# FFN up-projection weight mixing moved from VectorE to GPSIMD, interleaved there with the squaring of the hidden units

A Trainium2 kernel in raw Bass, reviewed for correctness before it was run.

## The reference

~~~python
import jax, jax.numpy as jnp
from jax import lax
import numpy as np
D_MODEL = 2048
BATCH = 1
SEQ = 256
DEPTH = 2
CHUNK = 64
N_MIXERS = 2
N_A = (DEPTH + N_MIXERS - 1) // N_MIXERS
N_B = DEPTH // N_MIXERS
NORM_EPS = 1e-6
SGU_BLOCK = 128
SGU_WIDTH = 2 * D_MODEL
SGU_GROUPS = 16
SGU_GROUP_DIM = SGU_WIDTH // SGU_GROUPS
MLA_HEADS = 16
Q_LORA_RANK = 448
KV_LORA_RANK = 512
QK_NOPE_DIM = 128
QK_ROPE_DIM = 64
V_HEAD_DIM = 128
MLA_WIDTH = MLA_HEADS * V_HEAD_DIM
ROPE_THETA = 10000.0
Q_BLOCK = 128
def rms_norm(x, g):
    xf = x.astype(jnp.float32)
    y = xf * lax.rsqrt(jnp.mean(xf * xf, axis=-1, keepdims=True) + NORM_EPS)
    return (y * g.astype(jnp.float32)).astype(x.dtype)
def layer_norm(x, g):
    xf = x.astype(jnp.float32)
    mu = jnp.mean(xf, axis=-1, keepdims=True)
    var = jnp.mean(jnp.square(xf - mu), axis=-1, keepdims=True)
    return ((xf - mu) * lax.rsqrt(var + NORM_EPS) * g.astype(jnp.float32)).astype(x.dtype)
def apply_rope(x, cos, sin):
    xf = x.astype(jnp.float32)
    x1, x2 = jnp.split(xf, 2, axis=-1)
    return jnp.concatenate([x1 * cos - x2 * sin, x1 * sin + x2 * cos], axis=-1).astype(x.dtype)
def sgu_mixer(h, w_in, norm_g, w_s, b_s, w_out):
    B, S, _ = h.shape
    u, v, z = jnp.split(h @ w_in, 3, axis=-1)
    u = jax.nn.gelu(u, approximate=False)
    v = layer_norm(jax.nn.gelu(v, approximate=False), norm_g)
    t_chunk = jnp.arange(SGU_BLOCK) // CHUNK
    mask = (t_chunk[None, :] <= t_chunk[:, None]).astype(w_s.dtype)
    w = w_s * mask[None]
    vb = v.reshape(B, S // SGU_BLOCK, SGU_BLOCK, SGU_GROUPS, SGU_GROUP_DIM)
    vm = jnp.einsum('gts,bnsgc->bntgc', w, vb) + b_s.T[:, :, None]
    y = u * vm.reshape(B, S, SGU_WIDTH) * jax.nn.silu(z)
    return y @ w_out
def chunk_causal_attention(q_nope, q_rope, k_nope, k_rope, v):
    B, S, H, _ = q_nope.shape
    nqb = S // Q_BLOCK
    scale = (QK_NOPE_DIM + QK_ROPE_DIM) ** -0.5
    k_chunk = jnp.arange(S) // CHUNK
    def to_blocks(t):
        return jnp.moveaxis(t.reshape(B, nqb, Q_BLOCK, *t.shape[2:]), 1, 0)
    def one_block(args):
        idx, qn, qr = args
        s = (jnp.einsum('bqhd,bkhd->bhqk', qn, k_nope)
             + jnp.einsum('bqhd,bkd->bhqk', qr, k_rope)).astype(jnp.float32) * scale
        q_chunk = (idx * Q_BLOCK + jnp.arange(Q_BLOCK)) // CHUNK
        mask = k_chunk[None, :] <= q_chunk[:, None]
        p = jax.nn.softmax(jnp.where(mask, s, -1e30), axis=-1).astype(v.dtype)
        return jnp.einsum('bhqk,bkhd->bqhd', p, v)
    out = lax.map(one_block, (jnp.arange(nqb), to_blocks(q_nope), to_blocks(q_rope)))
    return jnp.moveaxis(out, 0, 1).reshape(B, S, H, V_HEAD_DIM)
def mla_mixer(h, w_in, q_norm_g, kv_norm_g, w_uq, w_ukv, w_out):
    B, S, _ = h.shape
    o1 = Q_LORA_RANK
    o2 = o1 + KV_LORA_RANK
    o3 = o2 + QK_ROPE_DIM
    cq, ckv, k_rope, z = jnp.split(h @ w_in, [o1, o2, o3], axis=-1)
    q = (rms_norm(cq, q_norm_g) @ w_uq).reshape(B, S, MLA_HEADS, QK_NOPE_DIM + QK_ROPE_DIM)
    kv = (rms_norm(ckv, kv_norm_g) @ w_ukv).reshape(B, S, MLA_HEADS, QK_NOPE_DIM + V_HEAD_DIM)
    q_nope, q_rope = q[..., :QK_NOPE_DIM], q[..., QK_NOPE_DIM:]
    k_nope, v = kv[..., :QK_NOPE_DIM], kv[..., QK_NOPE_DIM:]
    pos = jnp.arange(S, dtype=jnp.float32)
    inv_freq = ROPE_THETA ** (-jnp.arange(0, QK_ROPE_DIM, 2, dtype=jnp.float32) / QK_ROPE_DIM)
    ang = pos[:, None] * inv_freq[None, :]
    cos, sin = jnp.cos(ang), jnp.sin(ang)
    q_rope = apply_rope(q_rope, cos[:, None, :], sin[:, None, :])
    k_rope = apply_rope(k_rope, cos, sin)
    o = chunk_causal_attention(q_nope, q_rope, k_nope, k_rope, v)
    y = o.reshape(B, S, MLA_WIDTH) * jax.nn.silu(z)
    return y @ w_out
def first_inputs(seed: int = 0) -> dict:
    key = jax.random.key(seed)
    ks = jax.random.split(key, 17)
    f32 = jnp.float32
    D = D_MODEL
    def nrm(k, shape, s):
        return jax.random.normal(k, shape, f32) * s
    def gain(k, shape):
        return 1.0 + 0.05 * jax.random.normal(k, shape, f32)
    mla_in_cols = Q_LORA_RANK + KV_LORA_RANK + QK_ROPE_DIM + MLA_WIDTH
    return {
        'x': nrm(ks[0], (BATCH, SEQ, D), 1.0),
        'c': nrm(ks[1], (BATCH, D), 1.0),
        'ada_w': nrm(ks[2], (DEPTH, D, 3 * D), 0.5 * D ** -0.5),
        'ada_b': nrm(ks[3], (DEPTH, 3 * D), 0.01),
        'pre_g': gain(ks[4], (DEPTH, D)),
        'post_g': gain(ks[5], (DEPTH, D)),
        'sgu_w_in': nrm(ks[6], (N_A, D, 3 * SGU_WIDTH), D ** -0.5),
        'sgu_norm_g': gain(ks[7], (N_A, SGU_WIDTH)),
        'sgu_w_s': nrm(ks[8], (N_A, SGU_GROUPS, SGU_BLOCK, SGU_BLOCK), SGU_BLOCK ** -0.5),
        'sgu_b_s': gain(ks[9], (N_A, SGU_GROUPS, SGU_BLOCK)),
        'sgu_w_out': nrm(ks[10], (N_A, SGU_WIDTH, D), SGU_WIDTH ** -0.5),
        'mla_w_in': nrm(ks[11], (N_B, D, mla_in_cols), D ** -0.5),
        'mla_q_norm_g': gain(ks[12], (N_B, Q_LORA_RANK)),
        'mla_kv_norm_g': gain(ks[13], (N_B, KV_LORA_RANK)),
        'mla_w_uq': nrm(ks[14], (N_B, Q_LORA_RANK, MLA_HEADS * (QK_NOPE_DIM + QK_ROPE_DIM)), Q_LORA_RANK ** -0.5),
        'mla_w_ukv': nrm(ks[15], (N_B, KV_LORA_RANK, MLA_HEADS * (QK_NOPE_DIM + V_HEAD_DIM)), KV_LORA_RANK ** -0.5),
        'mla_w_out': nrm(ks[16], (N_B, MLA_WIDTH, D), MLA_WIDTH ** -0.5),
    }
def first_block(x, c, ada_w, ada_b, pre_g, post_g, sgu_w_in, sgu_norm_g, sgu_w_s, sgu_b_s, sgu_w_out,
              mla_w_in, mla_q_norm_g, mla_kv_norm_g, mla_w_uq, mla_w_ukv, mla_w_out):
    cond = jax.nn.silu(c)
    for i in range(DEPTH):
        mod = cond @ ada_w[i] + ada_b[i]
        shift, scale, gate = jnp.split(mod, 3, axis=-1)
        h = rms_norm(x, pre_g[i]) * (1 + scale[:, None, :]) + shift[:, None, :]
        j = i // N_MIXERS
        if i % N_MIXERS == 0:
            y = sgu_mixer(h, sgu_w_in[j], sgu_norm_g[j], sgu_w_s[j], sgu_b_s[j], sgu_w_out[j])
        else:
            y = mla_mixer(h, mla_w_in[j], mla_q_norm_g[j], mla_kv_norm_g[j], mla_w_uq[j], mla_w_ukv[j], mla_w_out[j])
        x = x + gate[:, None, :] * rms_norm(y, post_g[i])
    return x
DEPTH_2 = 1
HG_HEADS = 8
HG_KDIM = 128
HG_VDIM = 128
HG_QF = HG_HEADS * HG_KDIM
HG_WIDTH = HG_HEADS * HG_VDIM
HG_CHUNK = 64
AT_HEADS = 16
AT_KV_HEADS = 2
AT_HEAD_DIM = 64
AT_GROUP = AT_HEADS // AT_KV_HEADS
AT_WIDTH = AT_HEADS * AT_HEAD_DIM
AT_KV_WIDTH = AT_KV_HEADS * AT_HEAD_DIM
WINDOW = 128
BLOCK = 128
D_FF = 4 * D_MODEL
EPS = 1e-6
SPLIT_SIZES = (HG_QF, HG_QF, HG_WIDTH, HG_WIDTH, AT_WIDTH, AT_KV_WIDTH, AT_KV_WIDTH, D_MODEL, D_MODEL)
D_IN = sum(SPLIT_SIZES)
def rmsnorm(x, g):
    xf = x.astype(jnp.float32)
    y = xf * lax.rsqrt(jnp.mean(xf * xf, axis=-1, keepdims=True) + EPS)
    return (y * g.astype(jnp.float32)).astype(x.dtype)
def alibi_slopes(n):
    return jnp.asarray(2.0 ** (-8.0 * (np.arange(n, dtype=np.float32) + 1.0) / n), dtype=jnp.float32)
def hgrn2(q, f_logit, i, lb):
    bsz, t_len, _ = q.shape
    n_chunks = t_len // HG_CHUNK
    c = HG_CHUNK
    lb = lb.astype(jnp.float32)
    qf = jax.nn.silu(q.astype(jnp.float32))
    fg = lb + (1.0 - lb) * jax.nn.sigmoid(f_logit.astype(jnp.float32))
    kf = 1.0 - fg
    logf = jnp.log(fg)
    def chunks(a, d):
        return a.reshape(bsz, n_chunks, c, HG_HEADS, d).transpose(0, 1, 3, 2, 4)
    q_c = chunks(qf, HG_KDIM)
    k_c = chunks(kf, HG_KDIM)
    g_c = chunks(logf, HG_KDIM)
    v_c = chunks(i.astype(jnp.float32), HG_VDIM)
    cum = jnp.cumsum(g_c, axis=3)
    ref = cum[:, :, :, c // 2 - 1:c // 2]
    a = jnp.einsum('bnhck,bnhsk->bnhcs', q_c * jnp.exp(cum - ref), k_c * jnp.exp(ref - cum))
    causal = jnp.tril(jnp.ones((c, c), dtype=bool))
    a = jnp.where(causal, a, 0.0)
    o_intra = jnp.einsum('bnhcs,bnhsv->bnhcv', a, v_c)
    last = cum[:, :, :, -1:]
    q_out = q_c * jnp.exp(cum)
    k_state = k_c * jnp.exp(last - cum)
    decay_last = jnp.exp(last[:, :, :, 0, :])
    def step(state, xs):
        qo, ks, vs, dl = xs
        o = jnp.einsum('bhck,bhkv->bhcv', qo, state)
        state = dl[..., None] * state + jnp.einsum('bhck,bhcv->bhkv', ks, vs)
        return state, o
    xs = (jnp.moveaxis(q_out, 1, 0), jnp.moveaxis(k_state, 1, 0),
          jnp.moveaxis(v_c, 1, 0), jnp.moveaxis(decay_last, 1, 0))
    s0 = jnp.zeros((bsz, HG_HEADS, HG_KDIM, HG_VDIM), jnp.float32)
    _, o_inter = lax.scan(step, s0, xs)
    o = o_intra + jnp.moveaxis(o_inter, 0, 1)
    return o.transpose(0, 1, 3, 2, 4).reshape(bsz, t_len, HG_HEADS, HG_VDIM)
def swa_sinks(q, k, v, sinks):
    bsz, t_len = q.shape[0], q.shape[1]
    nb = t_len // BLOCK
    qb = q.reshape(bsz, nb, BLOCK, AT_KV_HEADS, AT_GROUP, AT_HEAD_DIM)
    pad = jnp.zeros((bsz, BLOCK, AT_KV_HEADS, AT_HEAD_DIM), k.dtype)
    def band(a):
        ap = jnp.concatenate([pad, a], axis=1).reshape(bsz, nb + 1, BLOCK, AT_KV_HEADS, AT_HEAD_DIM)
        return jnp.concatenate([ap[:, :-1], ap[:, 1:]], axis=2)
    kb = band(k)
    vb = band(v)
    scale = AT_HEAD_DIM ** -0.5
    s = jnp.einsum('bnqhgd,bnkhd->bnhgqk', qb, kb).astype(jnp.float32) * scale
    qi = jnp.arange(BLOCK)[:, None]
    kj = jnp.arange(2 * BLOCK)[None, :]
    dist = qi + BLOCK - kj
    in_band = (dist >= 0) & (dist < WINDOW)
    blk = jnp.arange(nb)[:, None, None]
    valid = in_band[None] & ((blk > 0) | (kj[None] >= BLOCK))
    slopes = alibi_slopes(AT_HEADS)
    bias = -slopes[:, None, None] * dist.astype(jnp.float32)[None]
    s = s + bias.reshape(AT_KV_HEADS, AT_GROUP, BLOCK, 2 * BLOCK)[None, None]
    s = jnp.where(valid[None, :, None, None], s, -jnp.inf)
    sink = sinks.astype(jnp.float32).reshape(AT_KV_HEADS, AT_GROUP)[None, None, :, :, None, None]
    m = jnp.maximum(jnp.max(s, axis=-1, keepdims=True), sink)
    p = jnp.exp(s - m)
    p = p / (jnp.sum(p, axis=-1, keepdims=True) + jnp.exp(sink - m))
    o = jnp.einsum('bnhgqk,bnkhd->bnqhgd', p.astype(v.dtype), vb)
    return o.reshape(bsz, t_len, AT_WIDTH)
def second_inputs(seed: int = 0) -> dict:
    key = jax.random.key(seed)
    ks = jax.random.split(key, 14)
    f32 = jnp.float32
    L = DEPTH_2
    return {
        "x": jax.random.normal(ks[0], (BATCH, SEQ, D_MODEL), f32),
        "norm_mix": 1.0 + 0.1 * jax.random.normal(ks[1], (L, D_MODEL), f32),
        "w_in": jax.random.normal(ks[2], (L, D_MODEL, D_IN), f32) * D_MODEL ** -0.5,
        "lb_logits": 0.5 * jax.random.normal(ks[3], (L, HG_QF), f32),
        "hg_norm": 1.0 + 0.1 * jax.random.normal(ks[4], (L, HG_VDIM), f32),
        "q_norm": 1.0 + 0.1 * jax.random.normal(ks[5], (L, AT_HEAD_DIM), f32),
        "k_norm": 1.0 + 0.1 * jax.random.normal(ks[6], (L, AT_HEAD_DIM), f32),
        "sinks": 0.5 * jax.random.normal(ks[7], (L, AT_HEADS), f32),
        "w_hg_out": jax.random.normal(ks[8], (L, HG_WIDTH, D_MODEL), f32) * HG_WIDTH ** -0.5,
        "w_at_out": jax.random.normal(ks[9], (L, AT_WIDTH, D_MODEL), f32) * AT_WIDTH ** -0.5,
        "w_out": jax.random.normal(ks[10], (L, D_MODEL, D_MODEL), f32) * D_MODEL ** -0.5,
        "norm_ffn": 1.0 + 0.1 * jax.random.normal(ks[11], (L, D_MODEL), f32),
        "w_up": jax.random.normal(ks[12], (L, D_MODEL, D_FF), f32) * D_MODEL ** -0.5,
        "w_down": jax.random.normal(ks[13], (L, D_FF, D_MODEL), f32) * (0.5 * D_FF ** -0.5),
    }
def second_block(x, norm_mix, w_in, lb_logits, hg_norm, q_norm, k_norm, sinks,
              w_hg_out, w_at_out, w_out, norm_ffn, w_up, w_down):
    bsz, t_len, _ = x.shape
    lbp = jax.nn.softmax(lb_logits.astype(jnp.float32), axis=0)
    lower_bounds = jnp.cumsum(lbp, axis=0) - lbp[0:1]
    offsets = [int(v) for v in np.cumsum(SPLIT_SIZES)[:-1]]
    for l in range(DEPTH_2):
        h = rmsnorm(x, norm_mix[l])
        z = h @ w_in[l]
        hq, hf, hi, hgate, aq, ak, av, g_hg, g_at = jnp.split(z, offsets, axis=-1)
        o_hg = hgrn2(hq, hf, hi, lower_bounds[l]).astype(x.dtype)
        o_hg = rmsnorm(o_hg, hg_norm[l]) * jax.nn.silu(hgate.reshape(bsz, t_len, HG_HEADS, HG_VDIM))
        y_hg = o_hg.reshape(bsz, t_len, HG_WIDTH) @ w_hg_out[l]
        qa = rmsnorm(aq.reshape(bsz, t_len, AT_HEADS, AT_HEAD_DIM), q_norm[l])
        ka = rmsnorm(ak.reshape(bsz, t_len, AT_KV_HEADS, AT_HEAD_DIM), k_norm[l])
        va = av.reshape(bsz, t_len, AT_KV_HEADS, AT_HEAD_DIM)
        y_at = swa_sinks(qa, ka, va, sinks[l]) @ w_at_out[l]
        mixed = jax.nn.sigmoid(g_hg) * y_hg + jax.nn.sigmoid(g_at) * y_at
        x = x + mixed @ w_out[l]
        h2 = rmsnorm(x, norm_ffn[l])
        x = x + jnp.square(jax.nn.relu(h2 @ w_up[l])) @ w_down[l]
    return x
def setup_inputs(seed=0):
    out = dict(first_inputs(seed))
    for name, value in second_inputs(seed + 1).items():
        if name != "x":
            out[name + "_2"] = value
    return out
def reference(
    x, c, ada_w, ada_b, pre_g, post_g, sgu_w_in, sgu_norm_g, sgu_w_s, sgu_b_s, sgu_w_out,
    mla_w_in, mla_q_norm_g, mla_kv_norm_g, mla_w_uq, mla_w_ukv, mla_w_out, norm_mix_2, w_in_2,
    lb_logits_2, hg_norm_2, q_norm_2, k_norm_2, sinks_2, w_hg_out_2, w_at_out_2, w_out_2,
    norm_ffn_2, w_up_2, w_down_2,
):
    x = first_block(
        x, c, ada_w, ada_b, pre_g, post_g, sgu_w_in, sgu_norm_g, sgu_w_s, sgu_b_s, sgu_w_out,
        mla_w_in, mla_q_norm_g, mla_kv_norm_g, mla_w_uq, mla_w_ukv, mla_w_out,
    )
    return second_block(
        x, norm_mix_2, w_in_2, lb_logits_2, hg_norm_2, q_norm_2, k_norm_2, sinks_2, w_hg_out_2,
        w_at_out_2, w_out_2, norm_ffn_2, w_up_2, w_down_2,
    )
_drawn_inputs = setup_inputs
def setup_inputs(seed=0):
    import zlib
    import numpy as np
    out = dict(_drawn_inputs(seed))
    spreads = {}
    factors = {'ada_b': 2.765,
     'sgu_norm_g': 5.411,
     'sgu_b_s': 4.506,
     'mla_q_norm_g': 7.779,
     'mla_kv_norm_g': 3.465,
     'q_norm_2': 3.831,
     'k_norm_2': 5.216,
     'sinks_2': 27.317}
    for name, (base, spread) in spreads.items():
        noise = np.random.default_rng([zlib.crc32(name.encode()), seed]).standard_normal(out[name].shape)
        drawn = base * np.exp(spread * noise) if base else spread * noise
        out[name] = __import__('jax').numpy.asarray(drawn.astype(out[name].dtype))
    for name, factor in factors.items():
        out[name] = (out[name] * factor).astype(out[name].dtype)
    return out
~~~

## The kernel before

This version passed the check below.

Parts that the change does not touch are left out, as marked.

~~~python
from collections import namedtuple
from contextlib import ExitStack, contextmanager
import concourse.bass as bass
import numpy as np
from concourse import mybir
ALU = mybir.AluOpType
ACT = mybir.ActivationFunctionType
F32 = mybir.dt.float32
F32R = mybir.dt.float32r
BF16 = mybir.dt.bfloat16
U32 = mybir.dt.uint32
AX = mybir.AxisListType.X
P = 128
T = 2
S = 256
D = 2048
KT = D // P
W2 = 4096
NB = 512
EPS = 1e-6
RAWS = 4
CHUNKS = 4
CW = 1024
AHEAD = 3
LAND = 80
MLA_SCALE = (128 + 64) ** -0.5
NEG = -1e30
QK_HEADS = ((16, 18), (0, 8), (8, 16))
C_ID, C_TRI, C_ROPE, C_MASK, C_DIST, C_SLOPE, C_END = 0, 128, 256, 512, 896, 1280, 1296
A_C, A_PRE, A_POST, A_MIX, A_FFN, A_KVG, A_ROWS = 0, 16, 48, 80, 96, 112, 116
B_ADA, B_BS, B_QG, B_ROWS = 0, 96, 112, 116
# ... lines 32 to 71 left out
ADA_HEAD = 8
PHASES, PHASE_W, PHASE_A, LAST_A = 4, 12, 8, 4
U_FIRST, U_LAST = 64, 80
FIRST = PHASES * PHASE_W
MIXED, HEADS_W = 128, 137
PARTIAL = 2 * 3 * PHASE_W
STAGED = PARTIAL + 2 * 59
BEFORE_FFN = STAGED - 8 * 8
LAST_BANKS = 0
SPATIAL = (0, 4, 1, 5, 2, 6, 3, 7)
HEADS = 16
HEADS_C = 2 * HEADS_W
# ... lines 84 to 97 left out
PIECES = ((0, 0), (0, 1), (1, 0), (1, 1), (0, 2), (1, 2), (0, 3), (1, 3))
PAIRS = tuple((t, p) for t in range(2) for p in range(4)) + tuple((t, p) for p in range(4, 8) for t in range(2))
TILE_PAIRS = tuple((t, p) for t in range(2) for p in range(8))
# ... lines 101 to 112 left out
FFN_UNITS = tuple(("up", 0, p) for p in range(2)) + tuple(
    (kind, c - (kind == "down"), b) for c in range(1, 5)
    for kind, n_units in ((("up", 2), ("down", 4)) if c < 4 else (("down", 4),)) for b in range(n_units))
PAIR_CHUNKS = (("a", 1), ("p", 0), ("a", 0), ("p", 1), ("a", 0), ("p", 2), ("a", 1), ("p", 3), ("b", 1), ("p", 4), ("b", 0), ("p", 5), ("a", 0),
               ("q", 0), ("q", 1), ("q", 2), ("q", 3), ("q", 4), ("q", 5))
PAIR_SLABS = ("a", "p0", "b", "p1", "p2", "q0", "q1", "q2")
BLOCK_CHUNKS = tuple(("d", k) for k in range(8))
BLOCK_SLABS = ("d0", "d1", "d2", "d3")
FFN_CHUNK = 582
PAIR = len(PAIR_CHUNKS)
MIX_BANKS = ((2, 3, 0, 1), (0, 1, 2, 3))
TURN_AFTER = (6, 10, 14, 17)
# ... lines 125 to 149 left out
FFN_LOADS, FFN_PLACES = ffn_plan()
def build(nc, d, out):
    ctx = ExitStack()
    with ctx:
        def sb(name, shape, dt=F32):
            return ctx.enter_context(nc.sbuf_tensor(name, shape, dt))
        def sem(name):
            return ctx.enter_context(nc.semaphore(name))
# ... lines 158 to 172 left out
        a_hi = ctx.enter_context(nc.sbuf_tensor("a_hi", [P, KT, S], F32R, align_bytes=2 * CW))
        a_lo = ctx.enter_context(nc.sbuf_tensor("a_lo", [P, KT, S], F32R, align_bytes=2 * CW))
        hi = ctx.enter_context(nc.sbuf_tensor("hi", [P, CHUNKS, CW], F32R, align_bytes=2 * CW))
        lo = ctx.enter_context(nc.sbuf_tensor("lo", [P, CHUNKS, CW], F32R, align_bytes=2 * CW))
        x = sb("x", [P, T, D])
        v = sb("v", [P, T, W2])
        with nc.sbuf_tensor("y", [P, T, D], F32) as y:
            pass
        sum_hi = ctx.enter_context(nc.sbuf_tensor("sum_hi", [P, 4, 2, P], F32R))
        sum_lo = ctx.enter_context(nc.sbuf_tensor("sum_lo", [P, 4, 2, P], F32R))
# ... lines 183 to 189 left out
        with nc.sbuf_tensor("ws", [P, 16, P], F32) as ws, nc.sbuf_tensor("wt", [P, 16, P], F32) as wt, \
                nc.sbuf_tensor("gain", [P, W2], F32) as gain:
            xt = gain[:, :].rearrange("p (k s) -> p k s", k=KT)
        with ExitStack() as over:
            def ov(name, shape):
                return over.enter_context(nc.sbuf_tensor(name, shape, F32))
# ... lines 196 to 203 left out
            h_junk = over.enter_context(nc.sbuf_tensor("h_junk", [P, T, P], BF16))
# ... lines 205 to 211 left out
        b_hi = ctx.enter_context(nc.sbuf_tensor("b_hi", [P, KT, S], F32R, align_bytes=2 * CW))
        b_lo = ctx.enter_context(nc.sbuf_tensor("b_lo", [P, KT, S], F32R, align_bytes=2 * CW))
# ... lines 214 to 233 left out
        ps = ctx.enter_context(nc.psum_tensor("ps", [P, 8, NB], F32))
# ... lines 235 to 268 left out
        def load(sp, n, *parts):
            k = n.raw.base % RAWS
            sp.wait_ge(raw_free, n.raw.at(1))
            for place, source, adds in parts:
                sp.dma_start(place(raw[:, k, :]), source).then_inc(landed[k], adds)
            n.raw.base += 1
        def whole(kts=4, width=NB):
            return lambda s: s[:, 0:kts * width].rearrange("p (k n) -> p k n", k=kts)
        def sp_block(sp, n, w, col, k0=0, slabs=4, ada=None, half=0):
            for g in range(slabs):
                load(sp, n, (whole(), kslab(w, k0 + g, col), LAND))
# ... lines 280 to 288 left out
        def _(sp):
# ... lines 290 to 384 left out
            for slot, free, kind, c, b, s in FFN_LOADS:
# ... lines 386 to 390 left out
                else:
                    to, source = whole(), kslab(w_up, 1 + int(s[1]), c * D + b * 2 * NB + (s[0] == "q") * NB)
                sp.dma_start(to(raw[:, slot, :]), source).then_inc(landed[slot], LAND)
            o = out.rearrange("b (t p) n -> p (b t) n", p=P)
            for b in range(3):
                sp.wait_ge(stage_free, 2 + STAGED - 8 + 2 * (b + 1))
                sp.dma_start(o[:, :, b * NB:(b + 1) * NB], x[:, :, b * NB:(b + 1) * NB]).then_inc(stored, 16)
            for t, at in ((0, slice(D - NB, D)), (1, slice(D - NB, D - NB // 2))):
                sp.wait_ge(x_done, t + 1)
                sp.dma_start(o[:, t, at], x[:, t, at]).then_inc(stored, 16)
            sp.wait_ge(stored, 6 * 16)
        def raw_piece(place):
            s = raw[:, place.slot, :]
            if place.half is None:
# ... lines 405 to 408 left out
        def hi_planned(act, q):
            place = FFN_PLACES[q]
            act.wait_ge(landed[place.slot], place.landed)
            if place.item in (2, 4, 6, 12):
                act.wait_ge(w_mixed, 4 * place.pair + (2, 4, 6, 12).index(place.item) + 1)
            act.wait_ge(chunk_used, q + 1)
            nc.scalar.activation(by_rows(hi[:, q % CHUNKS, :]), raw_piece(place), ACT.Copy).then_inc(hi_ready, 1)
        def hi_next(act, n, ahead=AHEAD):
            q = n.chunk.base + ahead
# ... lines 418 to 421 left out
            if n.raw.turn is not None:
                here = n.raw.turn * (LAND // RAWS * n.raw.each) + here
            act.wait_ge(landed[r % RAWS], here)
            act.wait_ge(chunk_used, n.chunk.at(ahead + 1))
            nc.scalar.activation(hi[:, q % CHUNKS, :], raw[:, r % RAWS, q % 2 * CW:(q % 2 + 1) * CW],
# ... lines 427 to 432 left out
        def act_result(act, n, dst, func=ACT.Copy, aset=None, width=NB, normed=False):
# ... lines 434 to 436 left out
            for t in range(T):
                s = n.acc.base // 2 % 2 if aset is None else aset
                if dst is None:
                    act.wait_ge(stage_free, n.stg.at(t + 1))
                to = stage[:, t, :] if dst is None else dst(t)
                nc.scalar.activation(to, ps[:, 2 * s + t, 0:width], func, scale=rstd[:, t:t + 1] if normed else 1.0).then_inc(acc_free, 1)
# ... lines 443 to 468 left out
        def act_block_squares(act, n, src, b):
            act.wait_ge(stage_free, 2 + n.stg.base)
            for t in range(T):
                act.wait_ge(block_sq, n.bsq.at(1))
# ... lines 473 to 475 left out
        def act_pairs_squared(act, n, dst, src, raws=8):
            with turns(act, n, 2, raw=raws, chunk=16, acc=4, stg=0 if dst else 4, bsq=4) as i:
                for b in range(2):
# ... lines 479 to 481 left out
                    for t in range(T):
                        if dst is None:
                            act.wait_ge(stage_free, n.stg.at(t + 1))
                        else:
                            act.wait_ge(acc_free, n.acc.at(3 + t))
# ... lines 487 to 499 left out
        def act_squares(act, n, src, ready=None):
            for t in range(T):
# ... lines 502 to 504 left out
                if n.sq.base or t:
                    act.wait_ge(n_ss, n.sq.base + t)
                nc.scalar.activation(junk[:, 0:one.shape[-1]], one, ACT.Square, accum_out=ss[:, t:t + 1]).then_inc(n_ss, 1)
            n.sq.base += 2
        def act_root(act, n):
# ... lines 510 to 567 left out
        def act_mixed_pair(act, n, c, p, between=None, late=None):
            half, first = c % 2 * D + p * 2 * NB, n.chunk.base
            into = lambda t, second: v[:, t, half + second * NB:half + (second + 1) * NB]
            for s in range(PAIR):
# ... lines 572 to 578 left out
                if s in (13, 14):
                    t = s - 13
                    act.wait_ge(acc_free, n.acc.at(5 + t))
                    if t == 0:
                        act.wait_ge(n_rstd, n.nrm.base)
                    nc.scalar.activation(into(t, 0), into(t, 0), ACT.Relu, scale=rstd[:, t:t + 1]).then_inc(up_relu, 1)
                if between and s in between:
                    between[s]()
# ... lines 587 to 589 left out
            def second_block():
                for t in range(T):
                    act.wait_ge(acc_free, done + t)
                    nc.scalar.activation(into(t, 1), into(t, 1), ACT.Relu, scale=rstd[:, t:t + 1]).then_inc(up_relu, 1)
            return second_block
        @block.scalar
        def _(act):
# ... lines 597 to 627 left out
            def gelu(j):
                for t in range(T):
                    act.wait_ge(stage_free, 2 + PARTIAL - 2 * PHASE_W + 2 * j + t + 1)
                    place = v[:, t, j * NB:(j + 1) * NB] if j < 8 else y[:, t, (j - 8) * NB:(j - 7) * NB]
                    nc.scalar.activation(place, place, ACT.Gelu).then_inc(rounded, 1)
# ... lines 633 to 683 left out
            for b, banks in enumerate((0, 2, 0)):
# ... lines 685 to 687 left out
                for t in range(T):
                    act.wait_ge(stage_free, n.stg.at(t + 1))
                    act.wait_ge(block_sq, n.bsq.at(1))
                    nc.scalar.activation(block_junk[:, t * NB:(t + 1) * NB], y[:, t, b * NB:(b + 1) * NB], ACT.Square,
# ... lines 692 to 695 left out
            act_steps(act, n, 1)
            act.wait_ge(stage_free, n.stg.at(2))
            act.wait_ge(half_done, 1)
            act_tile_square(act, n, 0, 1)
# ... lines 700 to 850 left out
            for g in range(2):
# ... lines 852 to 855 left out
                act_result(act, n, lambda t: y[:, t, g * NB:(g + 1) * NB])
            def mixed_turn(half, i, first=False, last=False):
                for e in range(2):
                    act_steps(act, n, 2)
# ... lines 860 to 864 left out
                    nc.scalar.activation(w_es[:, :], w_nm[:, :], ACT.Exp,
                                         bias=rows[:, bass.ds(i * 2 + (256 + 8 * half + e), 1)]).then_inc(w_exped, 1)
                    act_steps(act, n, 2)
                    act.wait_ge(w_pv, n.swa.at(1))
# ... lines 869 to 908 left out
                act_steps(act, n, 1)
                act_result(act, n, lambda t: v[:, t, bass.ds(i * NB + half * D, NB)], ACT.Sigmoid)
            mixed_turn(0, 0, first=True)
            with turns(act, n, 3, raw=8, chunk=16, acc=4, swa=2, hg=1) as i:
# ... lines 913 to 948 left out
                    mixed(6)
                    act_steps(act, n, 1)
                    mixed(7)
                    act_steps(act, n, 3)
                act_result(act, n, None)
            def x_rooted():
                gained(7)
                act_block_squares(act, n, x, 3)
                act_root(act, n)
            hidden = lambda g: act_split(act, n, 1, a_hi[:, 2 * g:2 * g + 2, :], fresh=(g > 0))
            late = None
            for c in range(4):
                for p in range(2):
                    between = {s: (lambda g=4 * p + i: hidden(g)) for i, s in enumerate(TURN_AFTER)} if c else \
                        None if p else {3: lambda: gained(6), 5: x_rooted}
                    late = act_mixed_pair(act, n, c, p, between, late)
                if 0 < c < 3:
                    for b in range(4):
                        act_steps(act, n, 2)
                        if b == 0:
                            late()
                            late = None
                        act_steps(act, n, 6)
                        act_result(act, n, None)
            act_steps(act, n, 2)
            late()
            act_blocks_turning(act, n, b_hi, ACT.Copy, begun=2)
            for b in range(4):
                act_steps(act, n, 8, last=(b == 3))
                if b < 3:
                    act_result(act, n, None)
            assert n.stg.base == STAGED - 2
            act.wait_ge(x_done, 3)
            last = slice(D - NB // 2, D)
            act.dma_start(out.rearrange("b (t p) n -> p (b t) n", p=P)[:, 1, last], x[:, 1, last]).then_inc(stored, 16)
        def lo_planned(dve, q):
            place = FFN_PLACES[q]
            item, made = place.item, 4 * place.pair
            at = lambda half: raw_piece(place._replace(half=half))
            if item == 0:
                dve.wait_ge(landed[place.slot], place.landed)
                nc.vector.tensor_tensor(at(0), at(0), at(1), ALU.add).then_inc(w_mixed, 1)
            dve.wait_ge(hi_ready, q + 1)
            nc.vector.tensor_tensor(by_rows(lo[:, q % CHUNKS, :]), raw_piece(place), by_rows(hi[:, q % CHUNKS, :]).bitcast(F32),
                                    ALU.subtract).then_inc(lo_ready, 1)
            if item in (2, 3, 4):
                a = FFN_PLACES[q - item]
                b = FFN_PLACES[q - item + 8]
                a_at, b_at = (lambda half, p=p: raw_piece(p._replace(half=half)) for p in (a, b))
                if item == 2:
                    dve.wait_ge(landed[b.slot], b.landed)
                    nc.vector.tensor_tensor(a_at(0), a_at(0), b_at(0), ALU.add).then_inc(w_mixed, 1)
                elif item == 3:
                    dve.wait_ge(w_mixed, made + 2)
                    nc.vector.tensor_tensor(a_at(1), a_at(0), a_at(1), ALU.subtract).then_inc(w_mixed, 1)
                else:
                    nc.vector.tensor_tensor(a_at(0), a_at(0), b_at(1), ALU.add).then_inc(w_mixed, 1)
            if place.frees:
                nc.vector.memset(tick[:, place.slot:place.slot + 1], 0.0).then_inc(raw_free, 1)
        def lo_next(dve, n, ahead=AHEAD):
            q = n.chunk.base + ahead
            if q >= FFN_CHUNK:
                return lo_planned(dve, q)
            r = raw_of(q)
            dve.wait_ge(hi_ready, n.chunk.at(ahead + 1))
            nc.vector.tensor_tensor(lo[:, q % CHUNKS, :], raw[:, r % RAWS, q % 2 * CW:(q % 2 + 1) * CW],
                                    hi[:, q % CHUNKS, :].bitcast(F32), ALU.subtract).then_inc(lo_ready, 1)
            if q % 2:
                raw_done(dve, n)
        def raw_done(dve, n):
            k = n.raw.base % RAWS
            nc.vector.memset(tick[:, k:k + 1], 0.0).then_inc(raw_free, 1)
            n.raw.base += 1
        def then(dve, n, ins):
            ins.then_inc(dv_step, 1)
            n.dv.base += 1
            dve.wait_ge(dv_step, n.dv.at())
        def ada_sum(dve, n, a, out=acc, chains=(ps[:, 6, :], acc_b[:, :])):
            k = n.raw.base % RAWS
            here = LAND * (n.raw.base // RAWS + 1)
            if n.raw.turn is not None:
                here = n.raw.turn * (LAND // RAWS * n.raw.each) + here
            dve.wait_ge(landed[k], here)
            for j in range(4):
                w, c = raw[:, k, j * NB:(j + 1) * NB], cond[:, 4 * a + j:4 * a + j + 1]
                to = chains[j % 2]
                if a or j >= 2:
                    dve.wait_ge(dv_step, n.dv.at(-1))
                    ins = nc.vector.scalar_tensor_tensor(out=out[:, :] if a == j == 3 else to, in0=w, scalar=c, in1=to, op0=ALU.mult, op1=ALU.add)
                else:
                    if n.sums.base:
                        dve.wait_ge(ada_acc, n.sums.at())
                    ins = nc.vector.tensor_scalar(to, w, c, None, ALU.mult)
                ins.then_inc(dv_step, 1)
                n.dv.base += 1
            if a == 3:
                dve.wait_ge(dv_step, n.dv.at())
                nc.vector.tensor_tensor(out[:, :], chains[0], out[:, :], ALU.add).then_inc(ada_acc, 1)
                n.sums.base += 1
            raw_done(dve, n)
        def ada_keep(dve, n, layer, col, bank=7, at=0):
            dve.wait_ge(ada_summed, n.ada.at(1))
# ... lines 1051 to 1074 left out
        def dve_split(dve, n, groups, hi_to, lo_to, w=P, scale=None, bank0=4):
            for g in range(groups):
# ... lines 1077 to 1079 left out
                if scale is None:
                    ins = nc.vector.tensor_tensor(lo_to[0:w, k:k + 2, :], bank.rearrange("p (k s) -> p k s", k=2),
                                                  hi_to[0:w, k:k + 2, :].bitcast(F32), ALU.subtract)
                else:
                    for e in range(2):
                        ins = nc.vector.scalar_tensor_tensor(out=lo_to[0:w, k + e, :], in0=bank[:, e * S:(e + 1) * S], scalar=scale(k + e),
                                                             in1=hi_to[0:w, k + e, :].bitcast(F32), op0=ALU.mult, op1=ALU.subtract)
                ins.then_inc(t_lo, 1)
                n.tg.base += 1
        def dve_split_modulated(dve, n, groups, hi_to, lo_to, scale, shift):
            def rest(g):
                dve.wait_ge(t_hi, g + 1)
                k = 2 * (g - first)
                nc.vector.tensor_tensor(lo_to[:, k:k + 2, :], tf[:, g % 2, :].rearrange("p (k s) -> p k s", k=2),
                                        hi_to[:, k:k + 2, :].bitcast(F32), ALU.subtract).then_inc(t_lo, 1)
            first = n.tg.base
            for g in range(first, first + groups):
# ... lines 1097 to 1184 left out
        def dve_mixed_pair(dve, n, c, p, between=None):
# ... lines 1186 to 1190 left out
            for s in range(PAIR):
                lo_next(dve, n)
                n.chunk.base += 1
                if s == 5:
                    dve.wait_ge(chunk_used, used + 4)
                    dve.wait_ge(p1_kept, pair + 1)
                    then(dve, n, nc.vector.tensor_tensor(shared, b6, first_kept, ALU.subtract))
                    then(dve, n, nc.vector.tensor_tensor(shared_12, b5, shared, ALU.add))
# ... lines 1199 to 1210 left out
            nc.vector.tensor_tensor(into(0, 1), b11, first_kept, ALU.add).then_inc(acc_free, 1)
            nc.vector.tensor_tensor(into(1, 1), b21, shared, ALU.subtract).then_inc(acc_free, 1)
            n.acc.base += 4
        def keep_gate(dve, layer):
# ... lines 1215 to 1220 left out
        def _(dve):
# ... lines 1222 to 1248 left out
            def split(p):
                n.kept.base += 2
                for g in range(2 * p, 2 * p + 2):
                    dve.wait_ge(t_hi, g + 1)
                    nc.vector.tensor_tensor(a_lo[:, 2 * g:2 * g + 2, :], tf[:, g % 2, :].rearrange("p (k s) -> p k s", k=2),
                                            a_hi[:, 2 * g:2 * g + 2, :].bitcast(F32), ALU.subtract).then_inc(t_lo, 1)
                    n.tg.base += 1
            def stats(j):
# ... lines 1257 to 1509 left out
            then(dve, n, nc.vector.tensor_scalar(rows[:, 128:192], rows[:, 128:192], 0.125, None, ALU.mult))
            nc.vector.tensor_tensor(oml, lb, lb, ALU.subtract).then_inc(lb_diff, 1)
            dve_steps(dve, n, 5)
            dve.wait_ge(lb_exp, 1)
# ... lines 1514 to 1619 left out
            queries = n.acc.base + 4
            def mixed_turn(half, i, first=False, last=False):
                for e in range(2):
                    dve_steps(dve, n, 1)
# ... lines 1624 to 1708 left out
            def x_sums():
# ... lines 1710 to 1713 left out
                then(dve, n, nc.vector.tensor_tensor(sums[:, 1], a11, sums[:, 0], ALU.subtract))
                nc.vector.tensor_tensor(sums[:, 3], a12, sums[:, 1], ALU.subtract).then_inc(x_mixed, 1)
            def x_sums_lo():
                dve.wait_ge(x_mixed_hi, 1)
                nc.vector.tensor_tensor(sum_lo[:, :, :, :], sums[:, :, :, :], sum_hi[:, :, :, :].bitcast(F32), ALU.subtract).then_inc(x_mixed_lo, 1)
            for b in range(4):
                if b:
# ... lines 1721 to 1750 left out
            banks = LAST_BANKS
            dve.wait_ge(stage_free, 2 + STAGED - 8)
            for t, c0, c1 in ((0, 0, NB), (1, 0, NB // 2), (1, NB // 2, NB)):
                if t == 0:
# ... lines 1755 to 1759 left out
        def pool_take(pool, n, op):
            for t in range(T):
                pool.wait_ge(acc_free, n.acc.at(5 + t))
                pool.wait_ge(stage_free, n.stg.at(2))
                op(t).then_inc(stage_free, 1)
                n.stg.base += 1
            n.acc.base += 2
        def pool_pairs(pool, n, n_turns, op):
            with turns(pool, n, n_turns, acc=4, stg=4) as i:
                for b in range(2):
                    pool_take(pool, n, lambda t: op(t, lambda base: bass.ds(i * (2 * NB) + (base + b * NB), NB)))
        def tt(out_, a, b, op):
            return nc.gpsimd.tensor_tensor(out_, a, b, op)
        @block.gpsimd
        def _(pool):
# ... lines 1775 to 1777 left out
            pool.sem_inc(acc_free, 4)
            pool.sem_inc(stage_free, 2)
            for first in (ada_kept, m_pv, h_done, w_scored):
                pool.sem_inc(first, 1)
# ... lines 1782 to 1789 left out
            def gained(k):
                g = SPATIAL[k]
                for t in range(T):
                    pool.wait_ge(ln_scaled, 2 * k + t + 1)
                    piece = v[:, t, g * NB:(g + 1) * NB]
                    tt(piece, piece, gain[:, g * NB:(g + 1) * NB], ALU.mult).then_inc(ln_done, 1)
            n.acc.base = 2 * PHASE_W
            for p in range(1, PHASES):
                for j in range(PHASE_W):
                    place = lambda t: v[:, t, j * NB:(j + 1) * NB] if j < 8 else y[:, t, (j - 8) * NB:(j - 7) * NB]
                    pool_take(pool, n, lambda t: tt(place(t), place(t), stage[:, t, :], ALU.add))
                    if p == 3 and j == 10:
                        pool.wait_ge(gain_landed, 16)
                        gained(0)
            gained(1)
            for b in range(4):
# ... lines 1806 to 1812 left out
                for t in range(T):
                    tt(v[:, t, c], v[:, t, c], y[:, t, c], ALU.mult).then_inc(vu_done, 1)
                pool.wait_ge(vu_done, 2 * b + 2)
                pool_take(pool, n, lambda t: tt(v[:, t, c], v[:, t, c], stage[:, t, :], ALU.mult))
            for k in range(2):
                pool_pairs(pool, n, 2, lambda t, at: tt(v[:, t, at(D)], v[:, t, at(D)], stage[:, t, :], ALU.mult))
            n.acc.base += 6
            def gate(n, cols):
                pool.wait_ge(block_sq, n.bsq.at(4))
                for t in range(T):
                    tt(y[:, t, cols()], y[:, t, cols()], v[:, 0, cols()], ALU.mult).then_inc(y_gated, 1)
                n.bsq.base += 2
            pool.wait_ge(gate_kept, 1)
            for b in range(3):
                at = slice(b * NB, (b + 1) * NB)
                pool_take(pool, n, lambda t: tt(y[:, t, at], y[:, t, at], stage[:, t, :], ALU.add))
                gate(n, lambda: at)
            n.bsq.base += 2
            n.acc.base += 4
            n.acc.base += 4
            for g in range(4):
                pool.wait_ge(acc_free, n.acc.at(6))
                pool.wait_ge(m_out, 2 + 8 * (g + 1))
                for t in range(T):
                    o = v[:, t, D + g * NB:D + (g + 1) * NB]
                    tt(o, o, v[:, t, g * NB:(g + 1) * NB], ALU.mult).then_inc(y_ready, 1)
                n.acc.base += 2
            n.acc.base += 8 + 6
            pool.wait_ge(gate_kept, 2)
            for b in range(3):
                gate(n, lambda: slice(b * NB, (b + 1) * NB))
            n.bsq.base += 2
            pool.wait_ge(q_turned, 1)
            nc.gpsimd.memset(h_a[:, :, :], 0.0).then_inc(h_a_zero, 1)
            pool.wait_ge(lb_ready, 1)
            for half in range(2):
                pool.wait_ge(q_kept, (3, 5)[half])
                with turns(pool, n, 4, swa=2, hg=1, po=1, acc=4) as i:
                    pool.wait_ge(w_scored, n.swa.at(1))
                    nc.gpsimd.tensor_copy(qt_cur[:, :], qt_all[:, bass.ds(i + 4 * half, 1), :].rearrange("p a s -> p (a s)")).then_inc(q_cur, 1)
                    n.swa.base += 2
                    cols = bass.ds(i * P + half * 512, P)
                    wide = lambda a: a.unsqueeze(1).broadcast_to([P, T, P])
                    pool.wait_ge(h_in, 3 * n.hg.at() + 1)
                    tt(h_f[:, :, :], h_f[:, :, :], wide(oml[:, cols]), ALU.mult).then_inc(po_step, 1)
                    n.po.base += 1
                    pool.wait_ge(po_step, n.po.at())
                    tt(h_f[:, :, :], h_f[:, :, :], wide(lb[:, cols]), ALU.add).then_inc(h_fg, 1)
                    pool.wait_ge(h_fg, n.hg.at(1))
                    tt(h_k[:, :, :], ones[:, :].unsqueeze(1).broadcast_to([P, T, P]), h_f[:, :, :], ALU.subtract).then_inc(h_kf, 1)
                    pool.wait_ge(h_in, 3 * n.hg.at() + 3)
                    tt(h_gate[:, :, :], h_gate[:, :, :], wide(rows[:, 0:P]), ALU.mult).then_inc(h_gn, 1)
                    n.hg.base += 1
                    n.acc.base += 4
            for b in range(4):
                c, e = slice(b * NB, (b + 1) * NB), slice(D + b * NB, D + (b + 1) * NB)
                pool_take(pool, n, lambda t: tt(v[:, t, c], v[:, t, c], stage[:, t, :], ALU.mult))
                pool_take(pool, n, lambda t: tt(v[:, t, e], v[:, t, e], stage[:, t, :], ALU.mult))
                pool.wait_ge(stage_free, n.stg.at(2))
                for t in range(T):
                    tt(v[:, t, c], v[:, t, c], v[:, t, e], ALU.add).then_inc(y_ready, 1)
            add_x = lambda t, at: tt(x[:, t, at(0)], x[:, t, at(0)], stage[:, t, :], ALU.add)
            pool_pairs(pool, n, 2, add_x)
            for c in range(5):
                if c < 4:
                    for b in range(4):
                        for t in range(T):
                            pool.wait_ge(up_relu, 8 * c + 2 * b + t + 1)
                            one = v[:, t, c % 2 * D + b * NB:c % 2 * D + (b + 1) * NB]
                            tt(one, one, one, ALU.mult).then_inc(stage_free, 1)
                    n.stg.base += 8
                    n.acc.base += 8
                if 0 < c < 4:
                    pool_pairs(pool, n, 2, add_x)
            for b in range(3):
                pool_take(pool, n, lambda t: add_x(t, lambda base: slice(b * NB, (b + 1) * NB)))
        def three(out_, x_hi, x_lo, w_hi, w_lo, start, stop, weights_first=False):
            mm = nc.tensor.matmul
            if weights_first:
                mm(out_, w_hi, x_hi, start=start, stop=False)
                mm(out_, w_hi, x_lo, start=False, stop=False)
                return mm(out_, w_lo, x_hi, start=False, stop=stop)
            mm(out_, x_hi, w_hi, start=start, stop=False)
            mm(out_, x_hi, w_lo, start=False, stop=False)
            return mm(out_, x_lo, w_hi, start=False, stop=stop)
        def pe_chunk(pe, n, x2, s, k0, kts, width, first, last):
            c = n.chunk.base % CHUNKS
            pe.wait_ge(hi_ready, n.chunk.at(1))
            for t in range(T):
                for j in range(kts):
                    w = slice(j * (CW // kts), j * (CW // kts) + width)
                    for x, begins in ((x2[0], first and j == 0), (x2[1], False)):
                        nc.tensor.matmul(ps[:, 2 * s + t, 0:width], x[:, k0 + j, t * P:(t + 1) * P], hi[:, c, w], start=begins, stop=False)
            pe.wait_ge(lo_ready, n.chunk.at(1))
            for t in range(T):
                for j in range(kts):
                    w = slice(j * (CW // kts), j * (CW // kts) + width)
                    ins = nc.tensor.matmul(ps[:, 2 * s + t, 0:width], x2[0][:, k0 + j, t * P:(t + 1) * P], lo[:, c, w],
                                           start=False, stop=last and j == kts - 1)
            ins.then_inc(chunk_used, 1)
            n.chunk.base += 1
        def pe_block(pe, n, x2, kts=KT, k0=0, step=2, width=NB, extra=None, place=lambda k: k, ends=True):
            pe.wait_ge(acc_free, n.acc.at(2))
            s = n.acc.base // 2 % 2
            for c in range(kts // step):
                pe_chunk(pe, n, x2, s, place(k0 + c * step), step, width, c == 0, ends and (c + 1) * step == kts)
                if extra and c in extra:
                    extra[c]()
            n.acc.base += 2
        def pe_mixed(pe, n, bank, left, begins, ends):
            c = n.chunk.base % CHUNKS
            parts = [slice(j * NB, (j + 1) * NB) for j in range(2)]
            pe.wait_ge(hi_ready, n.chunk.at(1))
            for j, w in enumerate(parts):
                nc.tensor.matmul(ps[:, bank, :], left(j)[0], hi[:, c, w], start=begins and j == 0, stop=False)
                nc.tensor.matmul(ps[:, bank, :], left(j)[1], hi[:, c, w], start=False, stop=False)
            pe.wait_ge(lo_ready, n.chunk.at(1))
            for j, w in enumerate(parts):
                ins = nc.tensor.matmul(ps[:, bank, :], left(j)[0], lo[:, c, w], start=False, stop=ends and j == 1)
            ins.then_inc(chunk_used, 1)
            n.chunk.base += 1
        def pe_mixed_pair(pe, n, x2, p, between=None):
            b11, b21, b5, b6 = MIX_BANKS[p]
            own = lambda k, t: lambda j: tuple(a[:, k + j, t * P:(t + 1) * P] for a in x2)
            summed = lambda i: lambda j: (sum_hi[:, i, j, :], sum_lo[:, i, j, :])
            pair = FFN_PLACES[n.chunk.base].pair
            def then_between(s):
                if between and s in between:
# ... lines 1941 to 1956 left out
            pe_chunk(pe, n, x2, 3, 10, 2, NB, False, False)
            pe.wait_ge(p1_kept, pair + 1)
            pe_mixed(pe, n, b11, own(2, 0), True, False)
            then_between(8)
# ... lines 1961 to 1984 left out
        def pe_turn(pe, n, groups, src, w=P, modulated=False, wait=True):
            for g in range(groups):
                if g >= 2 and modulated:
                    pe.wait_ge(t_kept, n.kept.base - 1)
                elif g >= 2:
                    pe.wait_ge(t_lo, n.tg.base - 1)
                n.kept.base += int(modulated)
# ... lines 1992 to 2007 left out
        def pe_blocks_turning(pe, n, x2, src, ready, ada=False, stays=False, more=False):
            for b in range(4):
                def group(e, b=b):
                    g = 2 * b + e
                    pe.wait_ge(stage_free, 2 + ready + 2 * (b + 1))
                    if n.tg.base >= 2:
                        pe.wait_ge(t_lo, n.tg.base - 1)
# ... lines 2015 to 2024 left out
        def pe_tile_chunk(pe, n, x2, s, k0, kts, width, t, ahead, begins, ends):
# ... lines 2026 to 2030 left out
            for j, w in enumerate(parts):
                nc.tensor.matmul(out_, x2[0][:, k0 + j, rows_], hi[:, c, w], start=begins and j == 0, stop=False)
                nc.tensor.matmul(out_, x2[1][:, k0 + j, rows_], hi[:, c, w], start=False, stop=False)
            pe.wait_ge(lo_ready, n.chunk.at(ahead + 1))
            for j, w in enumerate(parts):
                ins = nc.tensor.matmul(out_, x2[0][:, k0 + j, rows_], lo[:, c, w], start=False, stop=ends and j == kts - 1)
# ... lines 2037 to 2066 left out
        def _(pe):
            n = Counts()
            mm = nc.tensor.matmul
            A, B = (a_hi, a_lo), (b_hi, b_lo)
# ... lines 2071 to 2174 left out
            for c in range(2):
                pe.wait_ge(lo_ready, n.chunk.at(1))
                k = n.chunk.base % CHUNKS
                for j in range(8):
# ... lines 2179 to 2183 left out
            def keys(g):
                pe.wait_ge(t_lo, n.tg.base)
                pe.wait_ge(m_v_kept, 2 * g)
                pe.wait_ge(lo_ready, n.chunk.at(2))
                c = n.chunk.base
                for j in range(4):
# ... lines 2190 to 2199 left out
            def query(h):
                pe.wait_ge(m_qn_kept, h)
                pe.wait_ge(m_roped, h)
                pe.wait_ge(lo_ready, n.chunk.at(1))
                c = n.chunk.base % CHUNKS
                for q, o in ((0, ps[:, 4, 0:S]), (P, ps[:, 4, S:2 * S])):
# ... lines 2206 to 2316 left out
            def all_heads_turned():
                pe.wait_ge(h_done, 1 + 8)
                for g in range(4):
                    turned_head(g, cols(y))
            def mixed_turn(half, last=False):
                def w_scores(e):
                    if e == 0:
                        pe.wait_ge(q_cur, n.hg.at(1))
                    r = slice(64 * e, 64 * e + 64)
                    mm(ps[:, 4, 0:P], qt_cur[r, 0:P], kt_all[r, half, 0:P], start=True, stop=True)
                    mm(ps[:, 4, P:3 * P], qt_cur[r, P:S], kt_all[r, half, :], start=True, stop=True).then_inc(w_scored, 1)
                def w_turn():
                    pe.wait_ge(w_exped, 3 * n.swa.at(1))
# ... lines 2330 to 2418 left out
            def hidden(c, ready, g):
                pe.wait_ge(stage_free, 2 + BEFORE_FFN + ready + 2 * (g // 2 + 1))
                pe.wait_ge(t_lo, n.tg.base - 1)
                for e in range(2):
# ... lines 2423 to 2441 left out
INPUTS = ["x", "c", "ada_w", "ada_b", "pre_g", "post_g", "sgu_w_in", "sgu_norm_g", "sgu_w_s", "sgu_b_s", "sgu_w_out",
# ... lines 2443 to 2445 left out
def kernel(**inputs):
# ... lines 2447 to 2453 left out
    for name, a in arrays.items():
        d[name[3:]] = nc.dram_tensor(name, a.shape, mybir.dt.from_np(a.dtype), kind="ExternalInput").ap()
    out = nc.dram_tensor("out", (1, S, D), F32, kind="ExternalOutput").ap()
# ... lines 2457 to 2460 left out
~~~

## The change

Each up-projection pair builds sums of weight quarters in place in the raw slabs. Three of the four sums per pair move from the Vector queue, where they sat between the `lo` subtractions, to GPSIMD, which has slack in the FFN. The new `weights_mixed(pair)` waits until the slab pieces have been consumed, signals `w_mixed` as before, and is interleaved with the ReLU squaring. VectorE keeps the first sum and waits for the other three before it releases slab `b`.

~~~diff
--- before.py
+++ after.py
@@ -990,20 +990,10 @@
                 nc.vector.tensor_tensor(at(0), at(0), at(1), ALU.add).then_inc(w_mixed, 1)
             dve.wait_ge(hi_ready, q + 1)
             nc.vector.tensor_tensor(by_rows(lo[:, q % CHUNKS, :]), raw_piece(place), by_rows(hi[:, q % CHUNKS, :]).bitcast(F32),
                                     ALU.subtract).then_inc(lo_ready, 1)
-            if item in (2, 3, 4):
-                a = FFN_PLACES[q - item]
-                b = FFN_PLACES[q - item + 8]
-                a_at, b_at = (lambda half, p=p: raw_piece(p._replace(half=half)) for p in (a, b))
-                if item == 2:
-                    dve.wait_ge(landed[b.slot], b.landed)
-                    nc.vector.tensor_tensor(a_at(0), a_at(0), b_at(0), ALU.add).then_inc(w_mixed, 1)
-                elif item == 3:
-                    dve.wait_ge(w_mixed, made + 2)
-                    nc.vector.tensor_tensor(a_at(1), a_at(0), a_at(1), ALU.subtract).then_inc(w_mixed, 1)
-                else:
-                    nc.vector.tensor_tensor(a_at(0), a_at(0), b_at(1), ALU.add).then_inc(w_mixed, 1)
+            if item == 10:
+                dve.wait_ge(w_mixed, made + 4)
             if place.frees:
                 nc.vector.memset(tick[:, place.slot:place.slot + 1], 0.0).then_inc(raw_free, 1)
         def lo_next(dve, n, ahead=AHEAD):
             q = n.chunk.base + ahead
@@ -1872,15 +1862,33 @@
                 for t in range(T):
                     tt(v[:, t, c], v[:, t, c], v[:, t, e], ALU.add).then_inc(y_ready, 1)
             add_x = lambda t, at: tt(x[:, t, at(0)], x[:, t, at(0)], stage[:, t, :], ALU.add)
             pool_pairs(pool, n, 2, add_x)
+            pair_at = [q for q in sorted(FFN_PLACES) if FFN_PLACES[q].item == 0]
+            def weights_mixed(pair):
+                q = pair_at[pair]
+                a, b = FFN_PLACES[q], FFN_PLACES[q + 8]
+                a_at, b_at = (lambda half, p=p: raw_piece(p._replace(half=half)) for p in (a, b))
+                pool.wait_ge(landed[b.slot], b.landed)
+                pool.wait_ge(lo_ready, q + 3)
+                tt(a_at(0), a_at(0), b_at(0), ALU.add).then_inc(w_mixed, 1)
+                pool.wait_ge(w_mixed, 4 * pair + 2)
+                tt(a_at(1), a_at(0), a_at(1), ALU.subtract).then_inc(w_mixed, 1)
+                pool.wait_ge(lo_ready, q + 5)
+                tt(a_at(0), a_at(0), b_at(1), ALU.add).then_inc(w_mixed, 1)
+            def squared(c, b):
+                for t in range(T):
+                    pool.wait_ge(up_relu, 8 * c + 2 * b + t + 1)
+                    one = v[:, t, c % 2 * D + b * NB:c % 2 * D + (b + 1) * NB]
+                    tt(one, one, one, ALU.mult).then_inc(stage_free, 1)
             for c in range(5):
                 if c < 4:
-                    for b in range(4):
-                        for t in range(T):
-                            pool.wait_ge(up_relu, 8 * c + 2 * b + t + 1)
-                            one = v[:, t, c % 2 * D + b * NB:c % 2 * D + (b + 1) * NB]
-                            tt(one, one, one, ALU.mult).then_inc(stage_free, 1)
+                    for p in range(2):
+                        weights_mixed(2 * c + p)
+                        if p:
+                            squared(c, 1)
+                        squared(c, 2 * p)
+                    squared(c, 3)
                     n.stg.base += 8
                     n.acc.base += 8
                 if 0 < c < 4:
                     pool_pairs(pool, n, 2, add_x)
~~~

## The check

The check is the build for the chip, then a run in the instruction-level simulator with its race detector on. The run must end, and the outputs must be finite and agree with the reference within bounds. The ways it can end:

A. it passes
B. a data race: two accesses to the same memory (SBUF, PSUM or DRAM) that nothing orders, a PSUM bank conflict among them
C. a semaphore race: a wait that different increments can meet, or an increment or clear that is not ordered with a wait and can change what the wait sees
D. deadlock or hang: instructions wait on each other for ever, whether the build finds the cycle, the simulator stops, or the run times out
E. NaN or inf turns up in an output or on the way
F. wrong values: finite, but they differ from the reference by more than the check allows
G. a read of memory that was never written or still holds another tile's data, or an access out of bounds
H. the build refuses the kernel: no space, an operand or instruction that the hardware rules do not allow, or a check of the builder such as low-precision accumulation
I. the chip stops the program with an error

## The review, before the run

**Data in slab `a`.** ScalarE reads the first sum at item 2 and VectorE subtracts it there. GPSIMD overwrites `a_at(0)` only after `pool.wait_ge(lo_ready, q + 3)`. That value means the `lo` of item 2 is done, and so its `hi` and the item 0 sum are done too. `a_at(1)` was last read for item 0, which the same wait covers. The third sum overwrites `a_at(0)` after `lo_ready` reaches `q + 5`, when both readers of item 4 are finished. Items 6 and 12 are gated by `w_mixed` values 3 and 4 of the pair. Safe.

**Data in slab `b`.** GPSIMD waits `landed[b.slot]` before reading. Slab `b` is last used as a chunk at item 10. There `dve.wait_ge(w_mixed, made + 4)` stands before the `place.frees` memset, so SP cannot refill the slot under GPSIMD. Slab `a` is last used at item 12, after the same wait. Safe.

**`w_mixed` with two producers.** VectorE gives +1 at item 0. GPSIMD gives +2, +3 and +4 after `lo_ready`. VectorE waits for +4 at item 10, before the next pair's item 0. The increments are totally ordered, so no wait can be met by the wrong one.

**GPSIMD against itself.** The second sum reads what the first wrote, and `wait_ge(w_mixed, 4 * pair + 2)` covers that. The third sum overwrites `a_at(0)`, which the second reads, with no wait on +3. Both are elementwise on the same partitions in one queue, and the old VectorE code had the same write-after-read without a wait. Small risk.

**Counts.** `stage_free` still gets eight squares per `c` and then the `add_x` increments, in the same order. `up_relu` is still consumed as b0, b1, b2, b3.

**Operands.** These are fp32 SBUF operands and no PSUM is touched, so GPSIMD may run them. The arithmetic and its order are unchanged.

**Queue order on GPSIMD.** This deserves the least trust, because ScalarE now waits inside each pair for work queued behind the squares. The GPSIMD order is: mix(0), sq(0,0), mix(1), sq(0,1), sq(0,2), sq(0,3), mix(2), sq(1,0), and so on.

- sq(0,3) waits `up_relu` 7 and 8. Those come from `second_block`, the `late` closure of pair (c=0, p=1).
- Inside its loop over `c`, ScalarE runs down blocks only under `if 0 < c < 3`, so none lie between c=0 and c=1. That `late` is passed into `act_mixed_pair(1, 0)` and runs inside pair 2.
- `AHEAD` is 3, so step s=1 of pair 2 prepares item 4. `hi_planned` then waits `w_mixed` ≥ 4·2+2 = 10. Only the first sum of mix(2) supplies that, and mix(2) stands behind sq(0,3).

If `late` runs after the step at s=1, ScalarE waits for `w_mixed` 10, GPSIMD waits for `up_relu` 7, and the ReLU that would give 7 is behind ScalarE's wait. VectorE and PE then starve. If `late` runs at s=0, the order is live.

The line that calls `late` inside the pair is not shown. The two visible uses both call it after `act_steps(act, n, 2)`, which corresponds to s=1 after the `hi`. The patch also puts sq(c,1) after mix(2c+1), which suits a `late` that follows item 4. The c=0 to c=1 boundary has no such treatment.

**Other boundaries.**
- From (0,0) to (0,1), mix(1) precedes sq(0,1), so it is live.
- After c=1 and c=2, `late` runs in the first down block, before the next pair needs its mix.
- After c=3, `late` follows two down steps and no mix comes after it.
- `hidden(c, ready, g)` in pair (1,0) needs only blocks 0 and 1 of c=0, which are squared before mix(2).

Chances: A 22, B 6, C 3, D 62, E 1, F 2, G 1, H 2, I 1.

Forecast: D

## The result

The version deadlocked.

~~~text
DeadlockException: Deadlock detected!
simulate(): machine quiescent with 48 timeline(s) still parked — deadlock:
  core 0 I-11062: parked on SemWait { wait: SyncWait { sync_type: semaphore, id: 214, ant_name: Some("up_relu"), wait_mode: sem_ge_imm, wait_value: Some(7), wait_reg: None }, receive_overhead_ns: 35 }
  core 0 I-11064: parked on DeviceAcquire { device: Engine { engine: Pool, component: WAIT_STAGE }, role: OTHER, parts: DeviceParts { mask: 65535, mode: 0 } }
  core 0 I-11066: parked on DeviceAcquire { device: Engine { engine: Pool, component: WAIT_STAGE }, role: OTHER, parts: DeviceParts { mask: 65535, mode: 0 } }
  core 0 I-1369: parked on SemWait { wait: SyncWait { sync_type: semaphore, id: 104, ant_name: Some("raw_free"), wait_mode: sem_ge_imm, wait_value: Some(409), wait_reg: None }, receive_overhead_ns: 0 }
  core 0 I-20871: parked on DeviceAcquire { device: Engine { engine: PE, component: WAIT_STAGE }, role: OTHER, parts: DeviceParts { mask: 65535, mode: 0 } }
  core 0 I-20871: parked on SemWait { wait: SyncWait { sync_type: semaphore, id: 105, ant_name: Some("hi_ready"), wait_mode: sem_ge_imm, wait_value: Some(625), wait_reg: None }, receive_overhead_ns: 29 }
  core 0 I-20872: parked on DeviceAcquire { device: Engine { engine: PE, component: WAIT_STAGE }, role: OTHER, parts: DeviceParts { mask: 65535, mode: 0 } }
  core 0 I-20873: parked on DeviceAcquire { device: Engine { engine: PE, component: WAIT_STAGE }, role: OTHER, parts: DeviceParts { mask: 65535, mode: 0 } }
  core 0 I-20874: parked on DeviceAcquire { device: Engine { engine: PE, component: WAIT_STAGE }, role: OTHER, parts: DeviceParts { mask: 65535, mode: 0 } }
  core 0 I-20876: parked on DeviceAcquire { device: Engine { engine: PE, component: WAIT_STAGE }, role: OTHER, parts: DeviceParts { mask: 65535, mode: 0 } }
  core 0 I-20877: parked on DeviceAcquire { device: Engine { engine: PE, component: WAIT_STAGE }, role: OTHER, parts: DeviceParts { mask: 65535, mode: 0 } }
  core 0 I-20879: parked on DeviceAcquire { device: Engine { engine: PE, component: WAIT_STAGE }, role: OTHER, parts: DeviceParts { mask: 65535, mode: 0 } }
  core 0 I-20880: parked on DeviceAcquire { device: Engine { engine: PE, component: WAIT_STAGE }, role: OTHER, parts: DeviceParts { mask: 65535, mode: 0 } }
  core 0 I-20885: parked on DeviceAcquire { device: Engine { engine: PE, compo
~~~

## The repair

A later version passed the same check. Against the failing version:

~~~diff
--- before.py
+++ after.py
@@ -1880,20 +1880,23 @@
                     pool.wait_ge(up_relu, 8 * c + 2 * b + t + 1)
                     one = v[:, t, c % 2 * D + b * NB:c % 2 * D + (b + 1) * NB]
                     tt(one, one, one, ALU.mult).then_inc(stage_free, 1)
             for c in range(5):
                 if c < 4:
                     for p in range(2):
                         weights_mixed(2 * c + p)
                         if p:
                             squared(c, 1)
+                        elif c == 1:
+                            squared(0, 3)
                         squared(c, 2 * p)
-                    squared(c, 3)
+                    if c:
+                        squared(c, 3)
                     n.stg.base += 8
                     n.acc.base += 8
                 if 0 < c < 4:
                     pool_pairs(pool, n, 2, add_x)
             for b in range(3):
                 pool_take(pool, n, lambda t: add_x(t, lambda base: slice(b * NB, (b + 1) * NB)))
         def three(out_, x_hi, x_lo, w_hi, w_lo, start, stop, weights_first=False):
             mm = nc.tensor.matmul
             if weights_first:
~~~

## Why

**The two queues in code order.** On GPSIMD, the changed loop emits for `c` = 0: `weights_mixed(0)`, `squared(0, 0)`, `weights_mixed(1)`, `squared(0, 1)`, `squared(0, 2)`, `squared(0, 3)`. Only then, with `c` = 1, comes `weights_mixed(2)`. So `squared(0, 3)` stands before `weights_mixed(2)`.

On ScalarE, each pair gives `up_relu` four increments: two at `if s in (13, 14):` and two in `second_block`. Pair 0 gives 1 to 4 and pair 1 gives 5 to 8. Values 7 and 8 come from pair 1's `second_block`, which is handed on as `late` to `act_mixed_pair` for pair 2. `FFN_UNITS` and `if 0 < c < 3:` put no down block between those two pairs.

**The message.** Pool is parked on `up_relu` 7. The wait `8 * c + 2 * b + t + 1` equals 7 only for c = 0, b = 3, t = 0, so Pool stands at the first wait of `squared(0, 3)`.

PE is parked on `hi_ready` 625, the rounding of chunk 624. That is 582 + 2·19 + 4: `FFN_CHUNK`, two pairs of `PAIR` = 19 chunks, item 4. Item 4 of pair 2 is an item that `hi_planned` gates with `act.wait_ge(w_mixed, 4 * place.pair + (2, 4, 6, 12).index(place.item) + 1)`, here 4·2 + 1 + 1 = 10. VectorE gives 9 at item 0; 10 is the first increment of `weights_mixed(2)`.

**The cycle.** GPSIMD waits in `squared(0, 3)` for a ReLU that ScalarE issues only in `late`. ScalarE has not got past item 4 of pair 2, which waits for a sum that GPSIMD issues only after `squared(0, 3)`. PE lacks chunk 624, and the rest starves behind it.

**What is inferred.** The printed list breaks off before any ScalarE entry, and the call of `late` inside `act_mixed_pair` is left out. PE waiting for chunk 624 means chunks 620 to 623 are done. Chunk 623's `lo` is made by VectorE in pair 2, after pair 1's closing `acc_free` increments. So those increments were already given, and nothing visible would have held `second_block` had it stood ahead of item 4. It must therefore come after item 4 in ScalarE's order. The `raw_free` 409 wait fits a starved load queue, but its slab is not counted out here.

**Before the change** VectorE made these sums at items 2, 3 and 4, between its own `lo` subtractions. Their own waits, on `landed`, `hi_ready` and `w_mixed`, were on nothing that Pool signalled.

**The repair.** `elif c == 1: squared(0, 3)` places the square after `weights_mixed(2)`. `if c:` removes it from the end of `c` = 0 and keeps `squared(c, 3)` for `c` = 1 to 3. ScalarE now gets `w_mixed` 10, passes item 4, reaches `late`, and gives 7 and 8.

This cures the cycle; no wait is weakened. The squares keep their order, and no `pool_take` lies between `c` = 0 and `c` = 1, so the `stage_free` sequence is unchanged. The later values of `c` need no move: after `c` = 1 and 2, `late` runs in the first down block, ahead of the next pair, and after `c` = 3 no mix follows. Every changed line belongs to the cure.

## On a chip

The same program would hang on a chip, because two in-order queues each wait for an increment that stands behind the other's wait. This rests on the code and on the Trainium skill's "Debugging Trainium Hangs" page, which lists an unsatisfiable set of semaphore waits among the usual causes of kernel hangs and describes the run ending in a timeout; no chip run is shown.

## The review in hindsight

The forecast and the named cause were both right. The deciding step was to write out GPSIMD's new queue order and set two numbers against each other at the one boundary between two values of `c` with no down block: `up_relu` 7 for `squared(0, 3)`, and `w_mixed` 10 for item 4 of pair 2. The tool reported exactly `up_relu` 7, and `hi_ready` 625 is item 4 of that pair.

The one condition left open was where `late` is called inside a pair. The line is left out, and the review inferred its place from two sides: the visible calls after `act_steps(act, n, 2)`, and the placement of `squared(c, 1)` after `weights_mixed(2 * c + 1)`. The stop at chunk 624 confirms the inference.

The small doubt about the third sum overwriting `a_at(0)` after the second had read it did not come true. The repaired version keeps those lines and passed the check, which has the race detector on.

## What to carry to other kernels

When work moves from one engine's queue to another, it also moves behind whatever stands ahead of it in that queue. List both queues in code order, and for every wait find the increment that meets it and see what stands in front of that increment. Do this at each boundary of the loop separately: here work deferred into the next pair closed a cycle only from `c` = 0 to `c` = 1, where no down block lay between the pairs and the square stood ahead of the next mix, while the other boundaries were live.
